# Pairing of attention heads across the two key/value groups in the mixer's score, softmax and value rounds, with the matching score PSUM and per-head column layout

A Trainium2 kernel in raw Bass, reviewed for correctness before it was run.

## The reference

~~~python
import math
import jax, jax.numpy as jnp
from jax import lax
import numpy as np
D_MODEL = 1024
BATCH = 1
SEQ = 2048
DEPTH = 1
DEC_BATCH = 1
DEC_SEQ = 64
PAST_LEN = 1024
CHUNK = 64
N_HEADS = 8
N_KV_HEADS = 2
HEAD_DIM = 64
Q_GROUP = N_HEADS // N_KV_HEADS
ATTN_WIDTH = N_HEADS * HEAD_DIM
KV_WIDTH = N_KV_HEADS * HEAD_DIM
WINDOW = 128
WINDOW_CHUNKS = WINDOW // CHUNK
CONV_CH = D_MODEL // 2
CONV_K = 31
MIX_WIDTH = ATTN_WIDTH + CONV_CH
IN_WIDTH = ATTN_WIDTH + 2 * KV_WIDTH + 2 * CONV_CH
N_BUCKETS = 32
MAX_DISTANCE = 128
N_GROUPS = 4
EXPERTS_PER_GROUP = 4
N_EXPERTS = N_GROUPS * EXPERTS_PER_GROUP
TOP_K = 2
D_EXPERT = D_MODEL // 4
ALPHA = (2 * DEPTH) ** 0.25
BETA = (8 * DEPTH) ** -0.25
LN_EPS = 1e-5
NEG_INF = -1e30
kernel_name = "hybrid_swa_conformer_hmoe_stream_step"
def layer_norm(x, g, b):
    xf = x.astype(jnp.float32)
    mu = jnp.mean(xf, -1, keepdims=True)
    xc = xf - mu
    var = jnp.mean(xc * xc, -1, keepdims=True)
    return (xc * lax.rsqrt(var + LN_EPS) * g.astype(jnp.float32) + b.astype(jnp.float32)).astype(x.dtype)
def t5_bucket(rel):
    nb = N_BUCKETS // 2
    max_exact = nb // 2
    ret = jnp.where(rel > 0, nb, 0)
    n = jnp.abs(rel)
    large = max_exact + (jnp.log(jnp.maximum(n, 1).astype(jnp.float32) / max_exact)
                         / math.log(MAX_DISTANCE / max_exact) * (nb - max_exact)).astype(jnp.int32)
    large = jnp.minimum(large, nb - 1)
    return ret + jnp.where(n < max_exact, n, large)
def relative_bias(rel, table):
    b = table[t5_bucket(rel)].astype(jnp.float32)
    tq, tk = rel.shape
    return jnp.transpose(b, (2, 0, 1)).reshape(N_KV_HEADS, Q_GROUP, tq, tk)
def sink_attention(q, k, v, bias, mask, sinks):
    logits = jnp.einsum('bcqkgd,bcskd->bckgqs', q, k).astype(jnp.float32) + bias
    logits = jnp.where(mask[None, :, None, None], logits, NEG_INF)
    sink = sinks.astype(jnp.float32).reshape(1, 1, N_KV_HEADS, Q_GROUP, 1, 1)
    m = jnp.maximum(jnp.max(logits, -1, keepdims=True), sink)
    p = jnp.exp(logits - m)
    probs = p / (jnp.sum(p, -1, keepdims=True) + jnp.exp(sink - m))
    out = jnp.einsum('bckgqs,bcskd->bcqkgd', probs.astype(v.dtype), v)
    b_, c_, tq = out.shape[:3]
    return out.reshape(b_, c_, tq, ATTN_WIDTH)
def banded_window_attention(q, k, v, table, sinks):
    B, T = q.shape[:2]
    nc = T // CHUNK
    qc = q.reshape(B, nc, CHUNK, N_KV_HEADS, Q_GROUP, HEAD_DIM)
    pad = jnp.zeros((B, WINDOW_CHUNKS, CHUNK, N_KV_HEADS, HEAD_DIM), k.dtype)
    kp = jnp.concatenate([pad, k.reshape(B, nc, CHUNK, N_KV_HEADS, HEAD_DIM)], 1)
    vp = jnp.concatenate([pad, v.reshape(B, nc, CHUNK, N_KV_HEADS, HEAD_DIM)], 1)
    kb = jnp.concatenate([kp[:, w:w + nc] for w in range(WINDOW_CHUNKS + 1)], axis=2)
    vb = jnp.concatenate([vp[:, w:w + nc] for w in range(WINDOW_CHUNKS + 1)], axis=2)
    tk = (WINDOW_CHUNKS + 1) * CHUNK
    key_chunk = jnp.arange(nc)[:, None] - WINDOW_CHUNKS + jnp.arange(WINDOW_CHUNKS + 1)[None, :]
    mask = jnp.repeat(key_chunk >= 0, CHUNK, axis=1)[:, None, :]
    rel = jnp.arange(tk)[None, :] - WINDOW - jnp.arange(CHUNK)[:, None]
    bias = relative_bias(rel, table)
    out = sink_attention(qc, kb, vb, bias, mask, sinks)
    return out.reshape(B, T, ATTN_WIDTH)
def cached_window_attention(q, k, v, cache_k, cache_v, table, sinks):
    L = cache_k.shape[1]
    T = q.shape[1]
    kf = jnp.concatenate([cache_k, k], 1)
    vf = jnp.concatenate([cache_v, v], 1)
    rel = jnp.arange(L + T)[None, :] - L - jnp.arange(T)[:, None]
    bias = relative_bias(rel, table)
    mask = jnp.ones((1, T, L + T), bool)
    out = sink_attention(q[:, None], kf[:, None], vf[:, None], bias, mask, sinks)[:, 0]
    return out, kf[:, -L:], vf[:, -L:]
def conformer_conv(a, g, hist, w_dw, b_dw, ln_g, ln_b):
    u = a * jax.nn.sigmoid(g)
    up = jnp.concatenate([hist, u], 1)
    y = lax.conv_general_dilated(up, w_dw[:, None, :], window_strides=(1,), padding='VALID',
                                 dimension_numbers=('NWC', 'WIO', 'NWC'),
                                 feature_group_count=CONV_CH) + b_dw
    y = jax.nn.silu(layer_norm(y, ln_g, ln_b))
    return y, up[:, -(CONV_K - 1):]
def hier_moe(h, w_group, b_group, w_erouter, b_erouter, w_gate, w_up, w_down):
    B, T, D = h.shape
    hf = h.reshape(-1, D)
    gl = (hf @ w_group).astype(jnp.float32) + b_group.astype(jnp.float32)
    gidx = jnp.argmax(gl, -1)
    pg = jnp.take_along_axis(jax.nn.softmax(gl, -1), gidx[:, None], -1)
    el = jnp.einsum('nd,dge->nge', hf, w_erouter).astype(jnp.float32) + b_erouter.astype(jnp.float32)
    el = jnp.take_along_axis(el, gidx[:, None, None], axis=1)[:, 0]
    tv, ti = lax.top_k(el, TOP_K)
    wk = jax.nn.softmax(tv, -1) * pg
    eidx = gidx[:, None] * EXPERTS_PER_GROUP + ti
    combine = jnp.einsum('nk,nke->ne', wk, jax.nn.one_hot(eidx, N_EXPERTS, dtype=jnp.float32)).astype(h.dtype)
    hg = jnp.einsum('nd,edf->nef', hf, w_gate)
    hu = jnp.einsum('nd,edf->nef', hf, w_up)
    act = jax.nn.silu(hg) * hu * combine[:, :, None]
    return jnp.einsum('nef,efd->nd', act, w_down).reshape(B, T, D)
def trunk_layer(x, c, hist_k, hist_v, hist_conv, table, p, prompt):
    (w_ada, b_ada, w_in, sinks, w_dw, b_dw, cln_g, cln_b, w_out, ln1_g, ln1_b,
     w_group, b_group, w_erouter, b_erouter, w_gate, w_up, w_down, ln2_g, ln2_b) = p
    B, T, _ = x.shape
    mod = jax.nn.silu(c) @ w_ada + b_ada
    sh1, sc1, g1, sh2, sc2, g2 = [m[:, None, :] for m in jnp.split(mod, 6, -1)]
    h = x * (1 + sc1) + sh1
    proj = h @ w_in
    o1 = ATTN_WIDTH
    o2 = o1 + KV_WIDTH
    o3 = o2 + KV_WIDTH
    o4 = o3 + CONV_CH
    q = proj[..., :o1].reshape(B, T, N_KV_HEADS, Q_GROUP, HEAD_DIM) * (HEAD_DIM ** -0.5)
    k = proj[..., o1:o2].reshape(B, T, N_KV_HEADS, HEAD_DIM)
    v = proj[..., o2:o3].reshape(B, T, N_KV_HEADS, HEAD_DIM)
    a = proj[..., o3:o4]
    g = proj[..., o4:]
    if prompt:
        attn = banded_window_attention(q, k, v, table, sinks)
        new_k, new_v = k[:, -WINDOW:], v[:, -WINDOW:]
        hist_conv = jnp.zeros((B, CONV_K - 1, CONV_CH), x.dtype)
    else:
        attn, new_k, new_v = cached_window_attention(q, k, v, hist_k, hist_v, table, sinks)
    conv, new_conv = conformer_conv(a, g, hist_conv, w_dw, b_dw, cln_g, cln_b)
    mix = jnp.concatenate([attn, conv], -1) @ w_out
    x = layer_norm(ALPHA * x + (1 + g1) * mix, ln1_g, ln1_b)
    h2 = x * (1 + sc2) + sh2
    ff = hier_moe(h2, w_group, b_group, w_erouter, b_erouter, w_gate, w_up, w_down)
    x = layer_norm(ALPHA * x + (1 + g2) * ff, ln2_g, ln2_b)
    return x, new_k, new_v, new_conv
def setup_inputs(seed: int = 0) -> dict:
    key = jax.random.key(seed)
    ks = jax.random.split(key, 32)
    f32 = jnp.float32
    def nrm(k, shape, s):
        return jax.random.normal(k, shape, f32) * s
    L_C = min(WINDOW, PAST_LEN)
    return {
        "x_prompt": nrm(ks[0], (BATCH, SEQ, D_MODEL), 1.0),
        "x_sample": nrm(ks[1], (DEC_BATCH, DEC_SEQ, D_MODEL), 1.0),
        "cache_attn_k": nrm(ks[2], (DEPTH, DEC_BATCH, L_C, N_KV_HEADS, HEAD_DIM), 1.0),
        "cache_attn_v": nrm(ks[3], (DEPTH, DEC_BATCH, L_C, N_KV_HEADS, HEAD_DIM), 1.0),
        "state_conv": nrm(ks[4], (DEPTH, DEC_BATCH, CONV_K - 1, CONV_CH), 0.5),
        "c_prompt": nrm(ks[5], (BATCH, D_MODEL), 1.0),
        "c_sample": nrm(ks[6], (DEC_BATCH, D_MODEL), 1.0),
        "rel_bias": nrm(ks[7], (N_BUCKETS, N_HEADS), 0.5),
        "w_ada": nrm(ks[8], (DEPTH, D_MODEL, 6 * D_MODEL), 0.1 * D_MODEL ** -0.5),
        "b_ada": nrm(ks[9], (DEPTH, 6 * D_MODEL), 0.01),
        "w_in": nrm(ks[10], (DEPTH, D_MODEL, IN_WIDTH), D_MODEL ** -0.5),
        "attn_sinks": nrm(ks[11], (DEPTH, N_HEADS), 0.5),
        "w_dw": nrm(ks[12], (DEPTH, CONV_K, CONV_CH), CONV_K ** -0.5),
        "b_dw": nrm(ks[13], (DEPTH, CONV_CH), 0.01),
        "conv_ln_g": 1.0 + nrm(ks[14], (DEPTH, CONV_CH), 0.01),
        "conv_ln_b": nrm(ks[15], (DEPTH, CONV_CH), 0.01),
        "w_out": nrm(ks[16], (DEPTH, MIX_WIDTH, D_MODEL), BETA * MIX_WIDTH ** -0.5),
        "ln1_g": 1.0 + nrm(ks[17], (DEPTH, D_MODEL), 0.01),
        "ln1_b": nrm(ks[18], (DEPTH, D_MODEL), 0.01),
        "w_group": nrm(ks[19], (DEPTH, D_MODEL, N_GROUPS), D_MODEL ** -0.5),
        "b_group": nrm(ks[20], (DEPTH, N_GROUPS), 0.01),
        "w_erouter": nrm(ks[21], (DEPTH, D_MODEL, N_GROUPS, EXPERTS_PER_GROUP), D_MODEL ** -0.5),
        "b_erouter": nrm(ks[22], (DEPTH, N_GROUPS, EXPERTS_PER_GROUP), 0.01),
        "w_gate": nrm(ks[23], (DEPTH, N_EXPERTS, D_MODEL, D_EXPERT), D_MODEL ** -0.5),
        "w_up": nrm(ks[24], (DEPTH, N_EXPERTS, D_MODEL, D_EXPERT), D_MODEL ** -0.5),
        "w_down": nrm(ks[25], (DEPTH, N_EXPERTS, D_EXPERT, D_MODEL), BETA * D_EXPERT ** -0.5),
        "ln2_g": 1.0 + nrm(ks[26], (DEPTH, D_MODEL), 0.01),
        "ln2_b": nrm(ks[27], (DEPTH, D_MODEL), 0.01),
    }
def reference(x_prompt, x_sample, cache_attn_k, cache_attn_v, state_conv, c_prompt, c_sample,
              rel_bias, w_ada, b_ada, w_in, attn_sinks, w_dw, b_dw, conv_ln_g, conv_ln_b, w_out,
              ln1_g, ln1_b, w_group, b_group, w_erouter, b_erouter, w_gate, w_up, w_down,
              ln2_g, ln2_b):
    yp, ys = x_prompt, x_sample
    pks, pvs, pcs, sks, svs, scs = [], [], [], [], [], []
    for l in range(DEPTH):
        p = (w_ada[l], b_ada[l], w_in[l], attn_sinks[l], w_dw[l], b_dw[l], conv_ln_g[l], conv_ln_b[l],
             w_out[l], ln1_g[l], ln1_b[l], w_group[l], b_group[l], w_erouter[l], b_erouter[l],
             w_gate[l], w_up[l], w_down[l], ln2_g[l], ln2_b[l])
        yp, pk, pv, pc = trunk_layer(yp, c_prompt, None, None, None, rel_bias, p, True)
        ys, sk, sv, sc = trunk_layer(ys, c_sample, cache_attn_k[l], cache_attn_v[l], state_conv[l],
                                     rel_bias, p, False)
        pks.append(pk); pvs.append(pv); pcs.append(pc)
        sks.append(sk); svs.append(sv); scs.append(sc)
    new_k_prompt = jnp.stack(pks)
    new_v_prompt = jnp.stack(pvs)
    new_conv_prompt = jnp.stack(pcs)
    new_k_sample = jnp.stack(sks)
    new_v_sample = jnp.stack(svs)
    new_conv_sample = jnp.stack(scs)
    return (yp, ys, new_k_prompt, new_v_prompt, new_conv_prompt, new_k_sample, new_v_sample, new_conv_sample)
_drawn_inputs = setup_inputs
def setup_inputs(seed=0):
    import zlib
    import numpy as np
    out = dict(_drawn_inputs(seed))
    spreads = {}
    factors = {'b_ada': 3.669,
     'attn_sinks': 8.0,
     'b_dw': 8.0,
     'conv_ln_g': 8.0,
     'conv_ln_b': 8.0,
     'ln1_g': 3.753,
     'ln1_b': 3.333,
     'b_group': 8.0,
     'b_erouter': 8.0,
     'ln2_g': 5.556,
     'ln2_b': 6.234}
    for name, (base, spread) in spreads.items():
        noise = np.random.default_rng([zlib.crc32(name.encode()), seed]).standard_normal(out[name].shape)
        drawn = base * np.exp(spread * noise) if base else spread * noise
        out[name] = __import__('jax').numpy.asarray(drawn.astype(out[name].dtype))
    for name, factor in factors.items():
        out[name] = (out[name] * factor).astype(out[name].dtype)
    return out
~~~

## The kernel before

This version passed the check below.

Parts that the change does not touch are left out, as marked.

~~~python
import math
from contextlib import ExitStack
import numpy as np
import concourse.bass as bass
from concourse import mybir
F32 = mybir.dt.float32
F16 = mybir.dt.float16
I32 = mybir.dt.int32
ALU = mybir.AluOpType
ACT = mybir.ActivationFunctionType
AX = mybir.AxisListType
P = 128
D = 1024
KD = D // P
SEQ = 2048
SMP = 64
HEADS = 8
KV = 2
GROUP = HEADS // KV
HD = 64
AW = HEADS * HD
KVW = KV * HD
CH = 512
CB = CH // P
TAPS = 31
HIST = TAPS - 1
INW = AW + 2 * KVW + 2 * CH
WIN = 128
CHUNK = 64
NBUCKET = 32
MAXDIST = 128
NG = 4
EPG = 4
NE = NG * EPG
DE = 256
KE = DE // P
NR = NG + NE
ALPHA = 2.0 ** 0.25
EPS = 1e-5
EPS_SCALED = EPS / (ALPHA * ALPHA)
NEG = -1e30
W_SCALE = 64.0
TILES = 1 + SEQ // P
TOKENS = SEQ + SMP
SLOT_TILES = (2 * TOKENS + NE * (P - 1)) // P
LOOP_FROM = 4
WEIGHT_RING = 4
NREL = 384
# ... lines 49 to 88 left out
def build(nc, a):
    hidden2 = nc.dram_tensor("hidden2", [TOKENS, D], F32)
    normed1 = nc.dram_tensor("normed1", [TOKENS, D], F32)
    expert_rows = nc.dram_tensor("expert_rows", [SLOT_TILES * P, D], F32)
    vec_rows = nc.dram_tensor("vec_rows", [6, 2, D], F32)
    bias_rows = nc.dram_tensor("bias_rows", [HEADS, NREL], F32)
    with ExitStack() as keep:
        def kept(name, shape, dt=F32):
            return keep.enter_context(nc.sbuf_tensor(name, shape, dt))
        K = {
            "ident": kept("ident", [P, P]),
            "mhalf": kept("mhalf", [P, 1]),
            "waited": keep.enter_context(nc.semaphore("waited")),
# ... lines 102 to 110 left out
        with ExitStack() as mixer:
            def held(name, shape, dt=F32):
                return mixer.enter_context(nc.sbuf_tensor(name, shape, dt))
            M = {
# ... lines 115 to 130 left out
        F = {
            "rows": kept("final_rows", [P, 4, D]),
            "x1": kept("x1", [P, 2, D]),
            "rows_loaded": keep.enter_context(nc.semaphore("final_rows_loaded")),
            "x1_loaded": [keep.enter_context(nc.semaphore(f"x1_loaded{n}")) for n in range(2)],
        }
        with ExitStack() as ring:
            def held(name, shape, dt=F32):
                return ring.enter_context(nc.sbuf_tensor(name, shape, dt))
            W = {
                "gate_up": held("w_gate_up_ring", [P, WEIGHT_RING, KD, 2, DE]),
                "down": held("w_down_ring", [P, WEIGHT_RING, KE, D]),
                "loaded": [ring.enter_context(nc.semaphore(f"w_loaded{n}")) for n in range(WEIGHT_RING)],
# ... lines 144 to 148 left out
ADA_CHUNKS = 12
ADA_COLS = 6 * D // ADA_CHUNKS
ADA_RING = 3
RAW_RING = 3
SPLITS_PER_CHUNK = 2
def setup(nc, a, K, M, vec_rows, bias_rows):
    with ExitStack() as ctx:
        def sb(name, shape, dt=F32):
            return ctx.enter_context(nc.sbuf_tensor(name, shape, dt))
        sems = []
        def sem(name):
            sems.append(nc.alloc_semaphore(name))
# ... lines 161 to 178 left out
        ps_t = ctx.enter_context(nc.psum_tensor("ps_setup_t", [P, 4, P], F32))
        ps_u = ctx.enter_context(nc.psum_tensor("ps_setup_u", [P, 4, P], F32))
        ps_b = ctx.enter_context(nc.psum_tensor("ps_setup_b", [P, 512], F32))
        ps_mod = [ctx.enter_context(nc.psum_tensor(f"ps_mod{n}", [2, ADA_COLS], F32)) for n in range(2)]
        ps_ada = ctx.enter_context(nc.psum_tensor("ps_ada", [P, 48, 2], F32))
        ps_v = ctx.enter_context(nc.psum_tensor("ps_vec", [P, P], F32))
# ... lines 185 to 220 left out
        with nc.Block() as block:
# ... lines 222 to 253 left out
            def _(act):
# ... lines 255 to 288 left out
                for i, (_, (hi, _), cols) in enumerate(pieces):
                    act.wait_ge(raw_loaded[i % RAW_RING], 16 * (i // RAW_RING + 1))
                    act.activation(hi, raw[:, i % RAW_RING, :cols], ACT.Copy, scale=W_SCALE).then_inc(hi_ready, 1)
                    if i >= 1 and i - 1 + RAW_RING < len(pieces):
                        act.wait_ge(hi_ready, i)
                        act.wait_ge(lo_ready, i)
                        load_piece(i - 1 + RAW_RING)
                act.wait_ge(vec_turned, 1)
                act.copy(vec_row[:], ps_v[0:96, :]).then_inc(vec_row_ready, 1)
                act.wait_ge(history_ready, 2)
                act.wait_ge(dw_ready, 1)
# ... lines 300 to 303 left out
            def _(pe):
# ... lines 305 to 307 left out
                def turn_small():
                    pe.wait_ge(small_loaded, 16 * 9)
                    pe.transpose(ps_u[:, 0, :], cache_k[:], K["ident"][:]).then_inc(history_turned, 1)
                    for c in range(CB):
                        mm = pe.transpose(ps_b[:, c * HIST:(c + 1) * HIST], conv_rows[:, c * P:(c + 1) * P], K["ident"][0:HIST, 0:HIST])
                    mm.then_inc(history_turned, 1)
                    pe.wait_ge(cols_ready, 1)
                    for c in range(CB):
                        mm = pe.transpose(ps_t[:, c, 0:TAPS], dw_rows[:, c * P:(c + 1) * P], K["ident"][0:TAPS, 0:TAPS])
                    mm.then_inc(dw_turned, 1)
                    pe.wait_ge(history_ready, 2)
                    pe.matmul(ps_b[0:HEADS, 0:NREL], table[:], onehot[:], start=True, stop=True).then_inc(bias_done, 1)
                pe.wait_ge(c_ready, 2)
                def turn_mod(c):
                    pe.wait_ge(mod_row_ready, c + 1)
                    for b in range(ADA_COLS // P):
                        mm = pe.transpose(ps_ada[:, c * (ADA_COLS // P) + b, :], mod_rows[:, c % 2, b * P:(b + 1) * P], K["ident"][0:2, 0:2])
                    mm.then_inc(mod_turned, 1)
                for c in range(ADA_CHUNKS):
                    pe.wait_ge(ada_loaded[c % ADA_RING], 16 * (c // ADA_RING + 1))
                    if c >= 2:
                        pe.wait_ge(mod_row_ready, c - 1)
                    for k in range(KD):
                        mm = pe.matmul(ps_mod[c % 2][:], c_silu[:, k:16:KD], w_ada[:, c % ADA_RING, k, :], start=(k == 0), stop=(k == KD - 1))
                    mm.then_inc(ada_done, 1)
                    if c == 0:
                        turn_small()
# ... lines 335 to 340 left out
            def _(dve):
# ... lines 342 to 346 left out
                dve.wait_ge(small_loaded, 16 * 9)
                dve.tensor_scalar(M["nsink"][:], M["sink"][:], -1.0, None, ALU.mult).then_inc(sink_ready, 1)
                split = 0
                for c in range(ADA_CHUNKS):
                    while split < min(len(pieces), SPLITS_PER_CHUNK * (c - 2)):
                        _, (hi, lo), cols = pieces[split]
                        dve.wait_ge(hi_ready, split + 1)
                        dve.scalar_tensor_tensor(lo, raw[:, split % RAW_RING, :cols], W_SCALE, hi, ALU.mult, ALU.subtract).then_inc(lo_ready, 1)
                        split += 1
                    dve.wait_ge(ada_done, c + 1)
# ... lines 357 to 378 left out
TURNS = [("y", 0, 2), ("z", 0, 2), ("q", 0, 0), ("k", 0, 0), ("h2", 0, 3), ("h2", 1, 3),
         ("p", 0, 1), ("p", 1, 1), ("p", 2, 1), ("p", 3, 1), ("u", 0, 0), ("x", 0, -1), ("x", 1, -1), ("o", 0, 1)]
PROJ_BANK = {"q": 1, "kv": 0, "g": 2, "a": 1}
OUT_BANK = {"lg": 0, "pv": 2, "out0": 0, "out1": 1}
# ... lines 383 to 396 left out
def mix(nc, a, K, M, vec_rows, hidden2, normed1):
    with ExitStack() as ctx:
        def sb(name, shape, dt=F32):
            return ctx.enter_context(nc.sbuf_tensor(name, shape, dt))
        def sem(name):
            return ctx.enter_context(nc.semaphore(name))
# ... lines 403 to 433 left out
        turn = [ctx.enter_context(nc.psum_tensor(f"turn{n}", [P, 4, P], F32)) for n in range(2)]
        y_sum = ctx.enter_context(nc.psum_tensor("y_sum", [P, CB, P], F32))
        score = [ctx.enter_context(nc.psum_tensor(f"score{n}", [P, 2, 2 * P], F32)) for n in range(2)]
        bank = [ctx.enter_context(nc.psum_tensor(f"bank{n}", [P, 512], F32)) for n in range(3)]
# ... lines 438 to 504 left out
        PB = {name: bank[n] for name, n in PROJ_BANK.items()}
        OB = {name: bank[n] for name, n in OUT_BANK.items()}
# ... lines 507 to 514 left out
        TAP_OPS = TAPS * CB
        TAP_CUTS = (10, 12, 13, 15, 22, 26, 28)
        Q0, K0, V0, A0, G0 = 0, AW, AW + KVW, AW + 2 * KVW, AW + 2 * KVW + CH
        with nc.Block() as block:
# ... lines 519 to 635 left out
            def _(act):
                def step(i):
                    if (j := lagged(i, 0)) is not None:
                        p, n = j[1] % 2, rows_of(j)
                        if not (is_tile(j, 0) or is_tile(j, 1)):
                            act.wait_ge(kT_ready, count(1, j))
                            act.wait_ge(scores_done, count(4, j, -4))
                            act.copy(M["kT"][:, p, 0:P], M["kT"][:, 1 - p, P:2 * P]).then_inc(carried, 1)
                            act.wait_ge(pv_done, count(4, j, -4))
                            if is_tile(j, 2):
                                act.wait_ge(cache_stored["sample"], 16 * 4)
                            act.copy(M["vprev"][:, p, :], M["kv"][:, 1 - p, KVW:2 * KVW]).then_inc(carried, 1)
                            act.wait_ge(uT_ready, count(1, j))
                            act.wait_ge(taps_done, count(TAP_OPS, j, -TAP_OPS))
                            act.copy(M["uT"][:, p, :, 0:HIST], M["uT"][:, 1 - p, :, P:P + HIST]).then_inc(carried, 1)
                    if (j := lagged(i, 3)) is not None:
                        n = rows_of(j)
                        for h in range(2):
                            act.wait_ge(out_done, count(2, j, h + 1))
                            if h == 0 and not is_tile(j, 0):
                                act.wait_ge(n1_ready, count(1, j))
                            act.copy(v1[:n, h * 512:(h + 1) * 512], OB[f"out{h}"][:n, :]).then_inc(out_copied, 1)
                    if (j := lagged(i, 2)) is not None:
                        n = rows_of(j)
# ... lines 660 to 662 left out
                        act.activation(y_tok[:n, :].rearrange("p (c q) -> p c q", c=CB), turn_bank("y", 0)[:n, :, :], ACT.Identity,
                                       scale=y_small[:n, 1:2], bias=y_small[:n, 2:3]).then_inc(y_normed, 1)
                    if (j := lagged(i, 0)) is not None:
                        p, n = j[1] % 2, rows_of(j)
# ... lines 667 to 669 left out
                        act.activation(q_tok[:n, :].rearrange("p (g s d) -> p s g d", g=GROUP, s=KV),
                                       PB["q"][:n, :].rearrange("p (s g d) -> p s g d", s=KV, g=GROUP),
                                       ACT.Copy, scale=HD ** -0.5 / W_SCALE).then_inc(q_ready, 1)
                    if (j := lagged(i, 2)) is not None:
                        n = rows_of(j)
# ... lines 675 to 677 left out
                        for c in range(CB):
                            act.activation(conv[:, c, :n], turn_bank("z", 0)[:, c, :n], ACT.Identity,
                                           scale=M["cols"][:, CLN_G + c:CLN_G + c + 1],
                                           bias=M["cols"][:, CLN_B + c:CLN_B + c + 1]).then_inc(z_ready, 1)
                        act.wait_ge(z_ready, count(4, j, 4))
                        act.activation(z_tanh[:, :, :n], conv[:, :, :n], ACT.Tanh).then_inc(z_tanh_ready, 1)
                    if (j := lagged(i, 0)) is not None:
                        p, n = j[1] % 2, rows_of(j)
                        act.wait_ge(proj_done, count(4, j, 2))
                        act.activation(M["kv"][:n, p, :], PB["kv"][:n, 0:2 * KVW], ACT.Copy, scale=1.0 / W_SCALE).then_inc(kv_ready, 1)
                    if (j := lagged(i, 3)) is not None:
                        n = rows_of(j)
                        act.wait_ge(l_shift_ready, count(1, j, 1))
                        if not is_tile(j, 0):
                            act.wait_ge(n1_stored, count(16, j))
                            act.wait_ge(x1_ready, count(2, j))
                        act.activation(n1[:n, :], v1[:n, :], ACT.Identity, scale=l_small[:n, 1:2], bias=l_small[:n, 2:3]).then_inc(n1_ready, 1)
                    if (j := lagged(i, 0)) is not None:
                        p, n = j[1] % 2, rows_of(j)
                        act.wait_ge(q_turned, count(1, j, 1))
                        if not (is_tile(j, 0) or is_tile(j, 1)):
                            act.wait_ge(scores_done, count(4, j, -4))
                        act.copy(qT[:, p, :, :n], turn_bank("q", 0)[:, :, :n]).then_inc(qT_ready, 1)
                        act.wait_ge(k_turned, count(1, j, 1))
                        act.copy(M["kT"][:, p, P:P + n], turn_bank("k", 0)[:, 0, :n]).then_inc(kT_ready, 1)
                    if (j := lagged(i, 2)) is not None:
                        n = rows_of(j)
                        act.wait_ge(conv_ready, count(1, j, 1))
                        if not is_tile(j, 0):
                            act.wait_ge(out_done, count(2, j))
                        act.copy(mixT[0][:, 4:8, :n], conv[:, :, :n]).then_inc(conv_hi_ready, 1)
                    if (j := lagged(i, 1)) is not None:
                        n = rows_of(j)
                        lo, hi = (P, 2 * P) if is_tile(j, 1) else (0, P + n)
                        if not is_tile(j, 0):
                            act.wait_ge(probs_ready, count(8, j))
                            act.wait_ge(p_turned, count(4, j))
                        act.copy(probs[:n, :, hi], M["nsink"][:n, :]).then_inc(sink_placed, 1)
                        if not is_tile(j, 0):
                            act.wait_ge(rden_ready, count(1, j))
                        act.wait_ge(sink_placed, count(1, j, 1))
                        for h in range(HEADS):
                            if h % 2 == 0:
                                act.wait_ge(scores_used, count(4, j, h // 2 + 1))
                            act.activation(probs[:n, h, lo:hi + 1], probs[:n, h, lo:hi + 1], ACT.Exp, scale=-1.0, bias=nmax[:n, h:h + 1],
                                           accum_out=den[:n, h:h + 1]).then_inc(probs_ready, 1)
                    if (j := lagged(i, 0)) is not None:
                        p, n = j[1] % 2, rows_of(j)
                        act.wait_ge(proj_done, count(4, j, 3))
                        if not is_tile(j, 0):
                            act.wait_ge(u_turned, count(1, j))
                        act.activation(gate[:n, :], PB["g"][:n, :], ACT.Tanh, scale=0.5 / W_SCALE).then_inc(gate_ready, 1)
                    if (j := lagged(i, 3)) is not None:
                        n = rows_of(j)
                        for h in range(2):
                            act.wait_ge(h2_turned, count(2, j, h + 1))
                            if h == 0 and not is_tile(j, 0):
                                act.wait_ge(logits_done, count(1, j))
                            act.copy(h2T[:, 4 * h:4 * h + 4, :n], turn_bank("h2", h)[:, :, :n]).then_inc(h2T_ready, 1)
                    if (j := lagged(i, 1)) is not None:
                        n = rows_of(j)
                        halves = halves_of(j)
                        for f in range(4):
# ... lines 741 to 748 left out
                            if len(halves) == 2 and n == P:
                                last = act.copy(pT[:, f % 2].rearrange("p h k q -> p (h k) q"), w[:, :, :])
                            last.then_inc(pT_ready, 1)
                    if (j := lagged(i, 0)) is not None:
                        p, n = j[1] % 2, rows_of(j)
                        act.wait_ge(u_turned, count(1, j, 1))
                        if not (is_tile(j, 0) or is_tile(j, 1)):
                            act.wait_ge(taps_done, count(TAP_OPS, j, -TAP_OPS))
                        act.activation(M["uT"][:, p, :, HIST:HIST + n], turn_bank("u", 0)[:, :, :n], ACT.Copy, scale=0.5 / W_SCALE).then_inc(uT_ready, 1)
                        if is_tile(i, 0) or is_tile(i, TILES - 1):
                            if is_tile(i, TILES - 1):
                                act.wait_ge(cache_stored["sample"], 16 * 4)
                            act.activation(u_out[:n, :], gate[:n, :], ACT.Copy, scale=0.5 / W_SCALE).then_inc(u_out_ready, 1)
                    if (j := lagged(i, -1)) is not None:
                        n = rows_of(j)
                        for h in range(2):
                            act.wait_ge(x_turned, count(2, j, h + 1))
                            if h == 0 and not is_tile(j, 0):
                                act.wait_ge(proj_done, count(4, j))
                            act.copy(hT[0][:, 4 * h:4 * h + 4, :n], turn_bank("x", h)[:, :, :n]).then_inc(hT_hi_ready, 1)
                    if (j := lagged(i, 1)) is not None:
                        n = rows_of(j)
                        act.wait_ge(pv_done, count(4, j, 4))
                        act.wait_ge(rden_ready, count(1, j, 1))
                        if not is_tile(j, 0):
                            act.wait_ge(o_turned, count(1, j))
                        for h in range(HEADS):
                            cols = slice(h * HD, (h + 1) * HD)
                            last = act.activation(o_tok[:n, cols], OB["pv"][:n, cols], ACT.Copy, scale=rden[:n, h:h + 1])
                        last.then_inc(o_ready, 1)
                    if (j := lagged(i, 1)) is not None:
                        n = rows_of(j)
                        act.wait_ge(o_turned, count(1, j, 1))
                        if not is_tile(j, 0):
                            act.wait_ge(out_done, count(2, j))
                        act.copy(mixT[0][:, 0:4, :n], turn_bank("o", 0)[:, :, :n]).then_inc(oT_hi_ready, 1)
                over_steps(act, step, first=-1)
            @block.vector
            def _(dve):
                def taps(j, first, last):
                    p, n = j[1] % 2, rows_of(j)
                    if first == 0:
                        dve.wait_ge(uT_ready, count(1, j, 1))
                        if not (is_tile(j, 0) or is_tile(j, 1)):
# ... lines 793 to 803 left out
                                dve.tensor_scalar(y_sum[:, c, :n], u, w, b, ALU.mult, ALU.add).then_inc(taps_done, 1)
                            else:
                                dve.wait_ge(taps_done, count(TAP_OPS, j, (k - 1) * CB + c + 1))
                                total = y[:, p, c, :n] if k == TAPS - 1 else y_sum[:, c, :n]
                                dve.scalar_tensor_tensor(total, u, w, y_sum[:, c, :n], ALU.mult, ALU.add).then_inc(taps_done, 1)
                def step(i):
                    j3, j2, j1, j0 = (lagged(i, lag) for lag in (3, 2, 1, 0))
                    def score_round(r):
                        j, n = j1, rows_of(j1)
                        lo, hi = (P, 2 * P) if is_tile(j, 1) else (0, P + n)
                        if r == 0 and not is_tile(j, 0):
                            dve.wait_ge(p_turned, count(4, j))
                            dve.wait_ge(probs_ready, count(8, j))
                        dve.wait_ge(scores_done, count(4, j, r + 1))
                        dve.sem_inc(waited, 1)
                        for s in range(2):
                            h = 2 * r + s
                            ins = dve.tensor_tensor_reduce(probs[:n, h, lo:hi], score[r % 2][:n, s, lo:hi], M["bias"][:n, h, lo:hi],
                                                           -1.0, M["nsink"][:n, h:h + 1], ALU.add, ALU.min, nmax[:n, h:h + 1])
                        ins.then_inc(scores_used, 1)
                    if j1 is not None:
                        taps(j1, 0, TAP_CUTS[0])
                    if j2 is not None:
                        j, n = j2, rows_of(j2)
                        dve.wait_ge(y_turned, count(1, j, 1))
                        dve.bn_stats(y_stat[:n, :], turn_bank("y", 0)[:n].rearrange("p c q -> p (c q)")).then_inc(y_stats, 1)
                        dve.wait_ge(y_stats, count(3, j, 1))
                        dve.sem_inc(waited, 1)
                        dve.bn_aggr(y_aggr[:n, :], y_stat[:n, :]).then_inc(y_stats, 1)
                        dve.wait_ge(y_stats, count(3, j, 2))
                        dve.tensor_scalar(y_small[:n, 0:1], y_aggr[:n, 1:2], EPS, None, ALU.add).then_inc(y_stats, 1)
                    if j1 is not None:
                        score_round(0)
                    if j2 is not None:
# ... lines 838 to 876 left out
                    if j1 is not None:
                        j, n = j1, rows_of(j1)
                        dve.wait_ge(probs_ready, count(8, j, 8))
                        if not is_tile(j, 0):
                            dve.wait_ge(o_ready, count(1, j))
                        dve.reciprocal(rden[:n, :], den[:n, :]).then_inc(rden_ready, 1)
                    if j1 is not None:
                        taps(j1, TAP_CUTS[4], TAP_CUTS[5])
# ... lines 885 to 909 left out
            def _(pe):
                def turn_in(i, name, n, parts, done):
                    wait_bank(pe, TURNS, i, name, n)
                    to = turn_bank(name, n)
                    for place, src, np_, nf in parts:
                        mm = pe.transpose(to[:nf, place, :np_], src, ident[:np_, :np_])
                    mm.then_inc(done, 1)
                def product(out, x, w, n, cols):
                    for k in range(KD):
                        for xp, wp in ((0, 0), (0, 1), (1, 0)):
                            mm = pe.matmul(out, x[xp][:, k, :n], w[wp][:, k, cols], start=(k == 0 and wp == xp), stop=(k == KD - 1 and xp == 1))
                    return mm
                def project(j, name, cols):
                    n = rows_of(j)
                    product(PB[name][:n, 0:cols.stop - cols.start], hT, M["w_in"], n, cols).then_inc(proj_done, 1)
                def score_round(j, r):
                    p, n = j[1] % 2, rows_of(j)
                    lo, hi = (P, 2 * P) if is_tile(j, 1) else (0, P + n)
                    if r == 0:
                        pe.wait_ge(qT_ready, count(1, j, 1))
                        pe.wait_ge(kT_ready, count(1, j, 1))
                        if not (is_tile(j, 0) or is_tile(j, 1)):
                            pe.wait_ge(carried, count(3, j, -3))
                    if r >= 2 or not is_tile(j, 0):
                        pe.wait_ge(scores_used, count(4, j, r - 1))
                    s = r // 2
                    for e in range(2):
                        g = (2 * r + e) % GROUP
                        mm = pe.matmul(score[r % 2][:n, e, lo:hi], qT[s * HD:(s + 1) * HD, p, g, :n],
                                       M["kT"][s * HD:(s + 1) * HD, p, lo:hi], start=True, stop=True)
                    mm.then_inc(scores_done, 1)
                def step(i):
                    j0, j1, j2, j3 = (lagged(i, lag) for lag in range(4))
                    if j2 is not None:
                        j, n = j2, rows_of(j2)
                        pe.wait_ge(taps_done, count(TAP_OPS, j, TAP_OPS))
                        turn_in(i, "y", 0, [(c, y[:, j[1] % 2, c, :n], P, n) for c in range(CB)], y_turned)
                    if j1 is not None:
                        score_round(j1, 0)
                        score_round(j1, 1)
                    if j0 is not None:
                        pe.wait_ge(hT_ready, count(2, j0, 2))
                        if j3 is not None:
                            pe.wait_ge(out_copied, count(2, j3, 2))
# ... lines 954 to 984 left out
                    if j3 is not None:
# ... lines 986 to 989 left out
                        else:
                            pe.wait_ge(out_copied, count(2, j3, 1))
                        for k in range(KD):
                            mm = pe.matmul(OB["lg"][:n, 0:NR], h2T[:, k, :n], M["w_router"][:, k, :], start=(k == 0), stop=(k == KD - 1))
                        mm.then_inc(logits_done, 1)
                    if j1 is not None:
                        j, p, n = j1, j1[1] % 2, rows_of(j1)
                        halves = halves_of(j)
                        def values(f):
                            pe.wait_ge(pT_ready, count(4, j, f + 1))
                            if f == 0:
                                if j0 is not None:
                                    pe.wait_ge(gate_ready, count(1, j0, 1))
                                else:
                                    pe.wait_ge(o_ready, count(1, j2, 1))
                            for e in range(2):
                                h = 2 * f + e
                                s = h // GROUP
                                for x, (kt, nk) in enumerate(halves):
                                    v = M["kv"][:nk, p, KVW + s * HD:KVW + (s + 1) * HD] if kt else M["vprev"][:nk, p, s * HD:(s + 1) * HD]
                                    mm = pe.matmul(OB["pv"][:n, h * HD:(h + 1) * HD], pT[:nk, f % 2, e, kt, :n], v,
                                                   start=(x == 0), stop=(x == len(halves) - 1))
                            mm.then_inc(pv_done, 1)
                        for f in range(4):
                            pe.wait_ge(probs_ready, count(8, j, 2 * f + 2))
                            turn_in(i, "p", f, [(2 * e + kt, probs[:n, 2 * f + e, kt * P:kt * P + nk], n, nk)
                                                for e in range(2) for kt, nk in halves], p_turned)
                            if f >= 1:
                                values(f - 1)
                        values(3)
                    if j0 is not None:
                        n = rows_of(j0)
                        pe.wait_ge(u_ready, count(1, j0, 1))
# ... lines 1023 to 1028 left out
                    if j2 is not None:
# ... lines 1030 to 1032 left out
                        for h in range(2):
# ... lines 1034 to 1040 left out
                            else:
                                pe.wait_ge(out_copied, count(2, j3, 2))
                            product(OB[f"out{h}"][:n, :], mixT, M["w_out"], n, slice(h * 512, (h + 1) * 512)).then_inc(out_done, 1)
                    if j1 is not None:
                        n = rows_of(j1)
# ... lines 1046 to 1057 left out
def route(nc, a, K, W):
    with ExitStack() as ctx:
        def sb(name, shape, dt=F32):
            return ctx.enter_context(nc.sbuf_tensor(name, shape, dt))
        def sem(name):
            return ctx.enter_context(nc.semaphore(name))
        T = TILES
        T_HALF = (T + 1) // 2
        PARTS = [(s, slice(t0, t1)) for s in range(2) for t0, t1 in ((0, T_HALF), (T_HALF, T))]
# ... lines 1067 to 1106 left out
        ps_rank = ctx.enter_context(nc.psum_tensor("ps_rank", [P, 512], F32))
        ps_total = ctx.enter_context(nc.psum_tensor("ps_total", [P, 512], F32))
        ps_slot = ctx.enter_context(nc.psum_tensor("ps_slot", [P, 512], F32))
# ... lines 1110 to 1119 left out
        with nc.Block() as block:
# ... lines 1121 to 1148 left out
            def _(pe):
# ... lines 1150 to 1154 left out
                for n, (s, ts) in enumerate(PARTS):
                    pe.wait_ge(onehots_ready, n + 1)
                    for t in range(ts.start, ts.stop):
                        mm = pe.matmul(ps_slot[:, 0:2 * SLOT_TILES], at_offset[:, s, t, :], at_tile[:, s, t].rearrange("p a j -> p (a j)"),
                                       start=(n == 0 and t == 0), stop=(n == len(PARTS) - 1 and t == T - 1))
                mm.then_inc(slots_done, 1)
            @block.vector
            def _(dve):
                made = [0]
                def done(ins):
                    made[0] += 1
                    ins.then_inc(v, 1)
                    dve.wait_ge(v, made[0])
                def over(x, n):
# ... lines 1169 to 1257 left out
def experts(nc, a, K, W, F, vec_rows, normed1, hidden2, expert_rows):
    with ExitStack() as ctx:
        def sb(name, shape, dt=F32):
            return ctx.enter_context(nc.sbuf_tensor(name, shape, dt))
        def sem(name):
            return ctx.enter_context(nc.semaphore(name))
# ... lines 1264 to 1276 left out
        turn = [ctx.enter_context(nc.psum_tensor(f"eturn{n}", [P, 4, P], F32)) for n in range(2)]
        ps_up = [ctx.enter_context(nc.psum_tensor(f"ps_up{n}", [P, 2, DE], F32)) for n in range(2)]
        ps_act = ctx.enter_context(nc.psum_tensor("ps_act", [P, KE, P], F32))
        ps_out = [ctx.enter_context(nc.psum_tensor(f"ps_out{n}", [P, 512], F32)) for n in range(2)]
# ... lines 1281 to 1311 left out
        with nc.Block() as block:
# ... lines 1313 to 1347 left out
            def _(act):
                def step(i):
                    turn_tile, up_tile, down_tile, store_tile = stages(i)
                    if turn_tile is not None:
                        j, c = turn_tile, turn_tile[1] % 2
                        needed = act.value_load(K["experts_needed"][0:1, tile_at(j)], min_val=1, max_val=NE)
                        b = act.value_load(K["tile_buffer"][0:1, tile_at(j)], min_val=0, max_val=WEIGHT_RING - 1)
                        def split(k, at=c):
                            act.activation(gate_up_parts[0][:, at, k:k + KD // 2, :, :].rearrange("p k a n -> p (k a n)"),
                                           w_gate_up[:, bass.ds(b, 1), k:k + KD // 2, :, :].rearrange("p b k a n -> p (b k a n)"),
                                           ACT.Copy, scale=W_SCALE).then_inc(gate_up_hi_ready, 1)
                        act.wait_ge(experts_loaded, needed)
                        act.sem_inc(waited, 1)
# ... lines 1361 to 1364 left out
                    if store_tile is not None:
                        j, c = store_tile, store_tile[1] % 2
                        if reused(j):
                            act.wait_ge(stored[c], half(j) * 16)
                            act.wait_ge(out_ready, count(2, j, -2))
                        act.activation(weight[:, c:c + 1], K["slot_weight"][:, tile_at(j)], ACT.Copy, scale=1.0 / W_SCALE).then_inc(weight_ready, 1)
                        act.wait_ge(weight_ready, count(1, j, 1))
                        for h in range(2):
                            act.wait_ge(down_done, count(2, j, h + 1))
                            act.activation(out_rows[:, c, h * 512:(h + 1) * 512], ps_out[h][:], ACT.Copy, scale=weight[:, c:c + 1]).then_inc(out_ready, 1)
                    if down_tile is not None:
                        j = down_tile
                        act.wait_ge(act_turned, count(1, j, 1))
                        if not is_tile(j, 0):
                            act.wait_ge(down_done, count(2, j))
                        act.copy(actT[0][:], ps_act[:]).then_inc(actT_hi_ready, 1)
                    if store_tile is not None:
                        j, c = store_tile, store_tile[1] % 2
                        act.wait_ge(out_ready, count(2, j, 2))
                        at = slice(j[1] * P, j[1] * P + P) if isinstance(j[0], int) else bass.ds(j[0] * (2 * P) + j[1] * P, P)
                        act.dma_start(expert_rows[at, :], out_rows[:, c, :]).then_inc(stored[c], 16)
                    if turn_tile is not None:
                        split(KD // 2)
                    if up_tile is not None:
                        j, c = up_tile, up_tile[1] % 2
                        act.wait_ge(up_done, count(1, j, 1))
                        if not is_tile(j, 0):
                            act.wait_ge(gate_ready, count(1, j))
                        act.activation(gate_tanh[:], ps_up[c][:, 0, :], ACT.Tanh, scale=0.5 / W_SCALE).then_inc(tanh_ready, 1)
                    if turn_tile is not None:
                        j, c = turn_tile, turn_tile[1] % 2
                        for h in range(2):
                            act.wait_ge(turned, count(2, j, h + 1))
                            act.copy(rowsT[0][:, c, 4 * h:4 * h + 4, :], turn[h][:, :, :]).then_inc(rowsT_hi_ready, 1)
                    if up_tile is not None:
                        j, c = up_tile, up_tile[1] % 2
# ... lines 1401 to 1404 left out
                        act.activation(down_parts[0][:, c, :, :].rearrange("p k n -> p (k n)"),
                                       w_down[:, bass.ds(b, 1), :, :].rearrange("p b k n -> p (b k n)"),
                                       ACT.Copy, scale=W_SCALE).then_inc(down_hi_ready, 1)
                over_tiles(act, step)
                for c in range(2):
# ... lines 1410 to 1499 left out
def finish(nc, a, K, F, normed1, expert_rows):
    with ExitStack() as ctx:
        def sb(name, shape, dt=F32):
            return ctx.enter_context(nc.sbuf_tensor(name, shape, dt))
        def sem(name):
            return ctx.enter_context(nc.semaphore(name))
# ... lines 1506 to 1514 left out
        ps_v = [[ctx.enter_context(nc.psum_tensor(f"ps_v{n}{h}", [P, 512], F32)) for h in range(2)] for n in range(SUM_RING)]
# ... lines 1516 to 1532 left out
        with nc.Block() as block:
# ... lines 1534 to 1552 left out
            def _(pool):
# ... lines 1554 to 1569 left out
                FIRST_AHEAD, BOTH_AHEAD = PICK_RING - 1, PICK_RING - 4
# ... lines 1571 to 1648 left out
_INS = ["x_prompt", "x_sample", "cache_attn_k", "cache_attn_v", "state_conv", "c_prompt", "c_sample", "rel_bias",
        "w_ada", "b_ada", "w_in", "attn_sinks", "w_dw", "b_dw", "conv_ln_g", "conv_ln_b", "w_out", "ln1_g", "ln1_b",
        "w_group", "b_group", "w_erouter", "b_erouter", "w_gate", "w_up", "w_down", "ln2_g", "ln2_b"]
_OUTS = [("y_prompt", (SEQ, D), (1, SEQ, D)), ("y_sample", (SMP, D), (1, SMP, D)),
# ... lines 1653 to 1656 left out
def kernel(**inputs):
# ... lines 1658 to 1667 left out
    for name, x in arrays.items():
        args[name] = nc.dram_tensor("in_" + name, x.shape, mybir.dt.from_np(x.dtype), kind="ExternalInput").ap()
    for name, shape, _ in _OUTS:
        args[name] = nc.dram_tensor(name, shape, F32, kind="ExternalOutput").ap()
# ... lines 1672 to 1675 left out
~~~

## The change

Each score round now takes one head from each key/value group, so its two 64-row matmuls use different halves of the PE rows and can overlap. Each group gets its own score bank, so the two row tiles never write the same bank together, and the round parity selects a half of that bank. Probabilities, running maxima and denominators are kept in round order (`at = KV * r + s`). The sink columns, the output scale and the value matmuls translate between that order and the true head number.

~~~diff
--- before.py
+++ after.py
@@ -711,9 +711,9 @@
                         lo, hi = (P, 2 * P) if is_tile(j, 1) else (0, P + n)
                         if not is_tile(j, 0):
                             act.wait_ge(probs_ready, count(8, j))
                             act.wait_ge(p_turned, count(4, j))
-                        act.copy(probs[:n, :, hi], M["nsink"][:n, :]).then_inc(sink_placed, 1)
+                        act.copy(probs[:n, :, hi].rearrange("p (g s) -> p g s", s=KV), M["nsink"][:n, :].rearrange("p (s g) -> p g s", s=KV)).then_inc(sink_placed, 1)
                         if not is_tile(j, 0):
                             act.wait_ge(rden_ready, count(1, j))
                         act.wait_ge(sink_placed, count(1, j, 1))
                         for h in range(HEADS):
@@ -773,9 +773,9 @@
                         if not is_tile(j, 0):
                             act.wait_ge(o_turned, count(1, j))
                         for h in range(HEADS):
                             cols = slice(h * HD, (h + 1) * HD)
-                            last = act.activation(o_tok[:n, cols], OB["pv"][:n, cols], ACT.Copy, scale=rden[:n, h:h + 1])
+                            last = act.activation(o_tok[:n, cols], OB["pv"][:n, cols], ACT.Copy, scale=rden[:n, KV * (h % GROUP) + h // GROUP:KV * (h % GROUP) + h // GROUP + 1])
                         last.then_inc(o_ready, 1)
                     if (j := lagged(i, 1)) is not None:
                         n = rows_of(j)
                         act.wait_ge(o_turned, count(1, j, 1))
@@ -815,12 +815,12 @@
                             dve.wait_ge(p_turned, count(4, j))
                             dve.wait_ge(probs_ready, count(8, j))
                         dve.wait_ge(scores_done, count(4, j, r + 1))
                         dve.sem_inc(waited, 1)
-                        for s in range(2):
-                            h = 2 * r + s
-                            ins = dve.tensor_tensor_reduce(probs[:n, h, lo:hi], score[r % 2][:n, s, lo:hi], M["bias"][:n, h, lo:hi],
-                                                           -1.0, M["nsink"][:n, h:h + 1], ALU.add, ALU.min, nmax[:n, h:h + 1])
+                        for s in range(KV):
+                            h, at = s * GROUP + r, KV * r + s
+                            ins = dve.tensor_tensor_reduce(probs[:n, at, lo:hi], score[s][:n, r % 2, lo:hi], M["bias"][:n, h, lo:hi],
+                                                           -1.0, M["nsink"][:n, h:h + 1], ALU.add, ALU.min, nmax[:n, at:at + 1])
                         ins.then_inc(scores_used, 1)
                     if j1 is not None:
                         taps(j1, 0, TAP_CUTS[0])
                     if j2 is not None:
@@ -931,12 +931,10 @@
                         if not (is_tile(j, 0) or is_tile(j, 1)):
                             pe.wait_ge(carried, count(3, j, -3))
                     if r >= 2 or not is_tile(j, 0):
                         pe.wait_ge(scores_used, count(4, j, r - 1))
-                    s = r // 2
-                    for e in range(2):
-                        g = (2 * r + e) % GROUP
-                        mm = pe.matmul(score[r % 2][:n, e, lo:hi], qT[s * HD:(s + 1) * HD, p, g, :n],
+                    for s in range(KV):
+                        mm = pe.matmul(score[s][:n, r % 2, lo:hi], qT[s * HD:(s + 1) * HD, p, r, :n],
                                        M["kT"][s * HD:(s + 1) * HD, p, lo:hi], start=True, stop=True)
                     mm.then_inc(scores_done, 1)
                 def step(i):
                     j0, j1, j2, j3 = (lagged(i, lag) for lag in range(4))
@@ -1001,11 +999,10 @@
                                 if j0 is not None:
                                     pe.wait_ge(gate_ready, count(1, j0, 1))
                                 else:
                                     pe.wait_ge(o_ready, count(1, j2, 1))
-                            for e in range(2):
-                                h = 2 * f + e
-                                s = h // GROUP
+                            for s in range(KV):
+                                e, h = s, s * GROUP + f
                                 for x, (kt, nk) in enumerate(halves):
                                     v = M["kv"][:nk, p, KVW + s * HD:KVW + (s + 1) * HD] if kt else M["vprev"][:nk, p, s * HD:(s + 1) * HD]
                                     mm = pe.matmul(OB["pv"][:n, h * HD:(h + 1) * HD], pT[:nk, f % 2, e, kt, :n], v,
                                                    start=(x == 0), stop=(x == len(halves) - 1))
~~~

## The check

The check is the build for the chip, then a run in the instruction-level simulator with its race detector on. The run must end, and the outputs must be finite and agree with the reference within bounds. The ways it can end:

A. it passes
B. a data race: two accesses to the same memory (SBUF, PSUM or DRAM) that nothing orders, a PSUM bank conflict among them
C. a semaphore race: a wait that different increments can meet, or an increment or clear that is not ordered with a wait and can change what the wait sees
D. deadlock or hang: instructions wait on each other for ever, whether the build finds the cycle, the simulator stops, or the run times out
E. NaN or inf turns up in an output or on the way
F. wrong values: finite, but they differ from the reference by more than the check allows
G. a read of memory that was never written or still holds another tile's data, or an access out of bounds
H. the build refuses the kernel: no space, an operand or instruction that the hardware rules do not allow, or a check of the builder such as low-precision accumulation
I. the chip stops the program with an error

## The review, before the run

**Score banks (least trusted).** `score[n]` is `[P, 2, 2 * P]` in F32. That is 512 words, exactly one 2 KiB bank each.

Before the change, round r wrote only `score[r % 2]`. PE filled one bank while DVE drained the other. Now every round writes `score[s][:n, r % 2, lo:hi]` for both s, so every round touches both banks and parity only picks a half.

The guard is unchanged: `if r >= 2 or not is_tile(j, 0): pe.wait_ge(scores_used, count(4, j, r - 1))`. It holds PE until round r-2 is drained and lets round r run beside DVE's round r-1.

With numbers, on the first tile:
- PE issues rounds 0 and 1 back to back with no `scores_used` wait.
- DVE starts round 0 at `scores_done >= 1` and reads columns 0..191 of both banks.
- PE round 1 writes columns 256..447 of the same two banks on the same partitions.
- Round 2 waits for `scores_used >= 1`, while DVE round 1 may still be reading both banks.
- Round 3 against DVE round 2 is alike.
- Round 0 of the next tile waits for `count(4, j, -1)`, so it may meet DVE round 3.

The bytes differ, but the banks and quadrants are the same. The Trainium skill's page "PSUM — Partial Sum Buffer" says that different engines on one bank and quadrant collide even at disjoint columns, and that the guard must be by bank. No other semaphore orders this pair. `scores_done` orders DVE round r-1 after PE round r-1, and nothing orders it before PE round r.

The taps that DVE runs between score rounds may keep the accesses apart in time, but they are not an ordering. To be safe, round r could wait for round r-1 to be drained, or the layout could use two banks per parity. All eight banks are taken: two turn, `y_sum`, two score and three `bank`.

**Two row tiles in one round.** s=0 uses partitions 0–63 into `score[0]`, and s=1 uses 64–127 into `score[1]`. The banks differ, so this pair is safe. `start=True` clears only written-bits, so unread scores in the other half keep their data.

**Same-half reuse.** Round r+2 rewrites the half of round r after `scores_used` for round r. This is ordered.

**Head mapping.** q is stored as `(g s d)`, so `qT[s * HD:..., p, r]` is head s*4+r, matching `h = s * GROUP + r`. Bias and nsink use that true h. `probs` and `nmax` use `at = 2r + s`.

**Sink.** The destination is split `(g s)` and the source is `(s g)` permuted to `g s`. Position 2g+s receives head 4s+g, and both shapes are [n, 4, 2]. This is correct.

**Exp.** The loop's `h` is now a position. `h // 2` is still the round, so the `scores_used` wait matches. `bias` and `accum_out` are in position order too.

**Values.** The transposes of `probs[:n, 2 * f + e]` give position 2f+e, which is group e and member f. `e, h = s, s * GROUP + f` agrees, and v is chosen by s. Each head's accumulation closes before the next `start`, as before.

**Output scale.** `KV * (h % GROUP) + h // GROUP` yields 0,2,4,6,1,3,5,7 for h=0..7, the inverse map. `rden` is in position order.

**Counts.** There are still four `scores_done`, four `scores_used`, eight `probs_ready`, four `p_turned`, four `pv_done` and one `sink_placed` per tile. No wait changed, so no new deadlock or semaphore race appears.

**Reuse of `probs`, `nmax`, `den`, `rden`.** The same whole-tile waits on `p_turned`, `probs_ready`, `rden_ready` and `o_ready` cover the permuted columns.

**Uninitialised reads.** Each position's `lo:hi` is written by DVE and column `hi` by the sink copy before Exp reads `lo:hi + 1`. The 64-row sample tile uses the same bounds.

**Numerics and legality.** Arithmetic and dtypes are the same, only reordered. The strided SBUF copy is an ordinary 3-D pattern with one PSUM input nowhere doubled.

The remaining doubt is whether the detector judges PSUM by bank or by byte. By byte this version would pass.

Chances: A 32%, B 60%, C 1%, D 1%, E 1%, F 2%, G 1%, H 1%, I 1%.
Forecast: B

## The result

The version failed with a data race.

~~~text
PsumBankConflict: PSUM bank conflict (core 0): DVE READ(score0) and the earlier PE WRITE(score0) both use PSUM bank 3, partitions 0-31, and nothing orders them: the earlier instruction is PE instruction #280 and engine DVE is only synchronized with PE instructions through #279. Two engines may not access one 2048-byte PSUM bank within the same 32-partition quadrant at the same time, reads included and whether or not their bytes overlap (here partitions 0-63 on PE and 0-63 on DVE): the bank is one single-ported RAM per partition and the hardware does not arbitrate. On trn2 the NEFF runs to completion and NRT reports TRAINIUM_NC_ERROR_TYPE_PSUM_COLLISION (NRT_EXEC_COMPLETED_WITH_ERR, code 1004), a colliding read can return corrupted data and a colliding Activation or DVE write is mostly dropped; measured for every pairing of a PE write, an Activation read or write and a DVE read or write in one block, clean across quadrants and across banks. Order the two with a semaphore wait, or put them on different banks. (neuron-cc's scheduler fences such pairs, in a pass concourse does not run; Tile serializes the accesses to each PSUM bank.)
Prior Instruction I-4527 :  PE Matmult out=[dt.float32@score0_set+256:[[512, 64], [1, 192]]] in=[dt.float32@kT_set:[[512, 64], [1, 192]], dt.float32@qT_set+128:[[1024, 64], [1, 64]]] start_tensor_calc=True stop_tensor_calc=True tile_size=(64, 64) tile_position=(0, 0) 
Current Instruction I-1761 : DVE TENSOR_TENSOR_REDUCE_ADD_MIN out=[dt.float32@probs_set:[[2056, 64], [1, 192]], dt.float32@nmax_set:[[8, 64], [1, 1]]] in=[dt.float32@score0_set:[[512, 64], [1, 192]], dt.float32@bias_set:[[2048, 64], [1, 192]], dt.float32@nsink_set:[[8, 64], [1, 1]], -1] isa_opcode=174 verify=True op_name=TENSOR_TENSOR_REDUCE_ADD_MIN rd1_en=True subdim=0 shape=CustomDveShape.TTSS imm2=0.0 row=1 perf_max=0 stateful=False 
~~~

## The repair

A later version passed the same check. Against the failing version:

~~~diff
--- before.py
+++ after.py
@@ -808,19 +808,19 @@
                                 dve.scalar_tensor_tensor(total, u, w, y_sum[:, c, :n], ALU.mult, ALU.add).then_inc(taps_done, 1)
                 def step(i):
                     j3, j2, j1, j0 = (lagged(i, lag) for lag in (3, 2, 1, 0))
                     def score_round(r):
                         j, n = j1, rows_of(j1)
                         lo, hi = (P, 2 * P) if is_tile(j, 1) else (0, P + n)
                         if r == 0 and not is_tile(j, 0):
                             dve.wait_ge(p_turned, count(4, j))
                             dve.wait_ge(probs_ready, count(8, j))
-                        dve.wait_ge(scores_done, count(4, j, r + 1))
+                        dve.wait_ge(scores_done, count(4, j, r // 2 * 2 + 2))
                         dve.sem_inc(waited, 1)
                         for s in range(KV):
                             h, at = s * GROUP + r, KV * r + s
                             ins = dve.tensor_tensor_reduce(probs[:n, at, lo:hi], score[s][:n, r % 2, lo:hi], M["bias"][:n, h, lo:hi],
                                                            -1.0, M["nsink"][:n, h:h + 1], ALU.add, ALU.min, nmax[:n, at:at + 1])
                         ins.then_inc(scores_used, 1)
                     if j1 is not None:
                         taps(j1, 0, TAP_CUTS[0])
                     if j2 is not None:
@@ -924,20 +924,20 @@
                     product(PB[name][:n, 0:cols.stop - cols.start], hT, M["w_in"], n, cols).then_inc(proj_done, 1)
                 def score_round(j, r):
                     p, n = j[1] % 2, rows_of(j)
                     lo, hi = (P, 2 * P) if is_tile(j, 1) else (0, P + n)
                     if r == 0:
                         pe.wait_ge(qT_ready, count(1, j, 1))
                         pe.wait_ge(kT_ready, count(1, j, 1))
                         if not (is_tile(j, 0) or is_tile(j, 1)):
                             pe.wait_ge(carried, count(3, j, -3))
-                    if r >= 2 or not is_tile(j, 0):
-                        pe.wait_ge(scores_used, count(4, j, r - 1))
+                    if r == 2 or r == 0 and not is_tile(j, 0):
+                        pe.wait_ge(scores_used, count(4, j, r))
                     for s in range(KV):
                         mm = pe.matmul(score[s][:n, r % 2, lo:hi], qT[s * HD:(s + 1) * HD, p, r, :n],
                                        M["kT"][s * HD:(s + 1) * HD, p, lo:hi], start=True, stop=True)
                     mm.then_inc(scores_done, 1)
                 def step(i):
                     j0, j1, j2, j3 = (lagged(i, lag) for lag in range(4))
                     if j2 is not None:
                         j, n = j2, rows_of(j2)
                         pe.wait_ge(taps_done, count(TAP_OPS, j, TAP_OPS))
~~~

## Which parts matter

Each of these was run through the same check:

- only the part of the repair at lines 817 to 817 (from `dve.wait_ge(scores_done, count(4, j, r + 1))`) of the failing version: failed with a data race ("PsumBankConflict: PSUM bank conflict (core 0): PE WRITE(score0) and the earlier DVE READ(score0) both use PSUM bank 3, partitions 0-31, and nothing orders them: the earlier instruction is DVE instruction #91 and engine PE is only synchronized with DVE instructions through #90. Two engines may not access one 2048-byte PSUM bank within the same 32-partition quadrant at the same time, reads included and whether or not their bytes overlap (here partitions 0-63 on DVE and 0-63 on PE): the bank is one single-ported RAM per partition and the hardware does not a")
- only the part of the repair at lines 933 to 934 (from `if r >= 2 or not is_tile(j, 0):`) of the failing version: failed with a data race, as before

## Why

**The fault.** The change altered what a score bank holds but kept the guards written for the old layout. Each `score[n]` is `[P, 2, 2 * P]` in F32, which is 512 words, or one 2 KiB bank.

Before the change, round r wrote only `score[r % 2]`. PE could fill one bank while DVE drained the other, so a guard two rounds deep was enough. After it, each round writes `score[s][:n, r % 2, lo:hi]` for both s. Every round now uses both banks, and the parity picks only a half of each.

The two waits still let neighbouring rounds overlap:
- DVE: `dve.wait_ge(scores_done, count(4, j, r + 1))` orders DVE round r after PE rounds up to r, but not after PE round r+1.
- PE: `pe.wait_ge(scores_used, count(4, j, r - 1))` orders PE round r after DVE rounds up to r-2, but not after DVE round r-1.

So, within a tile, neither wait orders PE round r+1 against DVE round r, on the same banks and partitions.

**How the message arises.** The DVE instruction reads `score0_set` at offset 0 into `probs_set` and `nmax_set` at offset 0. That gives `at` = 0, so it is round 0, s=0. Its 64 rows and 192 columns fit the 64-row tile, where `hi = P + n` = 192.

The PE instruction writes `score0_set+256`, the second half, and reads `qT_set+128`, which is slot p=0, r=1. It is therefore round 1, s=0.

On this tile PE issues `score_round(j1, 0)` and `score_round(j1, 1)` back to back, with no `scores_used` wait. DVE waits for `scores_done` to reach 1, which the last matmul of round 0 raises. The next score matmul is the one named. This agrees with DVE being synchronized through #279 while #280 is the prior write.

**The repair.** It makes the hand-over unit a pair of rounds.
- The DVE wait becomes `count(4, j, r // 2 * 2 + 2)`. Rounds 0 and 1 wait for two completions, and rounds 2 and 3 wait for four. DVE never reads while the second round of a pair is being written.
- The PE wait becomes `count(4, j, r)`, taken at r == 2 and at r == 0 of later tiles. PE starts a pair only when both rounds of the previous pair are drained, across tiles as well. Rounds 1 and 3 need no wait of their own, since their pair has already been cleared.

The runs of parts show that both halves are needed. With the DVE line alone, the conflict turns round: a PE write of `score0` against an earlier DVE read, 64 partitions on each side. In that mixture, within the 64-row tile, DVE round 0 is already covered by the wait for one, and PE round 3 still waits for two drained rounds. PE round 2 against DVE round 1 is the only pair left. With the PE lines alone, DVE round 0 still waits for one completion, and the run failed with a data race as before.

This cures the fault. The accesses to each score bank now alternate by semaphore. The price is that PE no longer fills a round while DVE drains the previous one. No timing is shown.

The permuted sink copy, the `rden` index, the `at` order and the value loop are untouched by the repair. They stand in the version that passed, and none of them picks a score bank or orders access to one, so they had no part in the failure.

**Not settled.** The full message of the run with only the PE lines is not printed. A one-round alternation, with PE round r waiting for r drained rounds and the DVE wait left at r + 1, would also order every pair by the same reasoning. It was not run.

## On a chip

Yes, it can do harm if the two accesses overlap in time: by the Trainium skill's page "PSUM — Partial Sum Buffer", a TensorE write and a VectorE access to one bank and quadrant raise a collision error, status 1004, even at disjoint columns, and a colliding read mostly returns wrong data. The tool message also names the collision error and code 1004, and says that a colliding read can return corrupted data. Nothing shown measures how often these rounds would really overlap on silicon.

## The review in hindsight

The review's forecast was right and it named the pair the tool reported. One further pair on its list, the next tile's PE round 0 against DVE round 3, is in fact ordered: before leaving a tile PE waits for all eight `probs_ready`, and the Exp that raises the last of them comes after ACT's wait for the fourth `scores_used`. The deciding step was to read the shape of `score[n]` as exactly one bank and then set the unchanged guard beside the new index: "Now every round writes `score[s][:n, r % 2, lo:hi]` for both s, so every round touches both banks and parity only picks a half." Counting the first tile then gave PE round 1 against DVE round 0. It also listed PE round 2 against DVE round 1, which fits the run with only the DVE line.

It kept 32% for a pass, on "whether the detector judges PSUM by bank or by byte". The run answers that it judges by bank and quadrant.

The places it closed as safe also held: the head and sink maps, the two row tiles in separate banks, and unread scores surviving `start=True` in the other half. All of them are in the version that passed.

## What to carry to other kernels

When a change moves data between PSUM tensors, redo the double-buffering argument in banks, not bytes: ask which bank each trip now touches and whether the old depth of the guard still fits. Two halves of one 2 KiB bank are not two buffers between engines, because disjoint columns of one bank and quadrant still collide. Check both directions, reader against the next write and writer against the last read; here repairing either side alone still failed.
